# A change to a kernel

A Trainium2 kernel in Tile. Each change is traced through the code before it is run; then its result is given, and at the end why.

## The inputs

From the reference program:

~~~python
D_MODEL = 2048
BATCH = 1
SEQ = 256
DEPTH = 1
HEAD_DIM = 128
N_HEADS = D_MODEL // HEAD_DIM
N_HEADS_SB = N_HEADS // 2
N_HEADS_DIL = N_HEADS - N_HEADS_SB
D_SB = N_HEADS_SB * HEAD_DIM
D_DIL = N_HEADS_DIL * HEAD_DIM
QKV_WIDTH = 3 * (D_SB + D_DIL)
DILATED_BRANCHES = ((128, 1), (512, 4), (2048, 16))
QUERY_BLOCK = 128
D_FF = 5504
CONV_WIDTH = 3
ROPE_THETA = 10000.0
RMS_EPS = 1e-6
DEPTH_2 = 2
CHUNK = 64
Q_BLOCK = 128
MLA_HEADS = 8
QK_NOPE = 128
QK_ROPE = 64
V_HEAD = 128
Q_LORA = 512
KV_LORA = 256
MLA_WIDTH = MLA_HEADS * V_HEAD
CONV_WIDTH_2 = D_MODEL - MLA_WIDTH
CONV_GROUPS = 8
CONV_K = 31
D_FF_2 = 4 * D_MODEL
LN_EPS = 1e-5
ALPHA = (2.0 * DEPTH_2) ** 0.25
BETA = (8.0 * DEPTH_2) ** -0.25
IN_COLS = Q_LORA + KV_LORA + QK_ROPE + 2 * CONV_WIDTH_2
_drawn_inputs = setup_inputs
def setup_inputs(seed=0):
    out = dict(first_inputs(seed))
    for name, value in second_inputs(seed + 1).items():
        if name != "x":
            out[name + "_2"] = value
    return out
def setup_inputs(seed=0):
    import zlib
    import numpy as np
    out = dict(_drawn_inputs(seed))
    spreads = {}
    factors = {'conv_b': 3.392,
     'ln_in_g_2': 2.852,
     'ln_in_b_2': 2.731,
     'g_q_2': 8.0,
     'w_uq_2': 2.73,
     'g_kv_2': 8.0,
     'b_glu_2': 8.0,
     'b_dw_2': 6.101,
     'g_cln_2': 8.0,
     'b_cln_2': 8.0}
    for name, (base, spread) in spreads.items():
        noise = np.random.default_rng([zlib.crc32(name.encode()), seed]).standard_normal(out[name].shape)
        drawn = base * np.exp(spread * noise) if base else spread * noise
        out[name] = __import__('jax').numpy.asarray(drawn.astype(out[name].dtype))
    for name, factor in factors.items():
        out[name] = (out[name] * factor).astype(out[name].dtype)
    return out
~~~

## The kernel

This version passes the check below. Parts that the changes do not touch are left out, as marked.

~~~python
from contextlib import ExitStack
import numpy as np
import concourse.bass as bass
import concourse.tile as tile
from concourse import mybir
from concourse._compat import with_exitstack
F32 = mybir.dt.float32
F32R = mybir.dt.float32r
I32 = mybir.dt.int32
AF = mybir.ActivationFunctionType
ALU = mybir.AluOpType
AX = mybir.AxisListType
PSUM = bass.MemoryType.PSUM
P = 128
S = 256
D = 2048
DFF = 5504
DFF2 = 8192
RMS_EPS = 1e-6
LN_EPS = 1e-5
ALPHA = 4.0 ** 0.25
SC1 = 128 ** -0.5
SC2 = 192 ** -0.5
ROUND = 12582912.0
# ... lines 25 to 27 left out
VECS = [
# ... lines 29 to 33 left out
NV = sum(n for _, n in VECS)
NVB = -(-NV // P)
# ... lines 36 to 39 left out
    ones = np.ones((P, P))
    tri = k > q
    sbm = k < q
    def causal2(f):
        m = f(np.arange(S)[:, None], np.arange(S)[None, :])
        return np.concatenate([m[:P, :P], m[P:, :]], axis=1)
    def count(qq, kk):
        dist = qq - kk
        c = (dist <= 128).astype(np.int64) + (dist % 4 == 0) + (dist % 16 == 0)
        return np.where(dist >= 0, c, 0)
    cnt = causal2(count)
    mla = causal2(lambda qq, kk: (kk // 64) <= (qq // 64))
    inv1 = (10000.0 ** (-np.arange(0, 128, 2) / 128)).astype(np.float32)
    ang = (np.arange(S, dtype=np.float32)[:, None] * inv1[None, :]).astype(np.float64)
    cos = np.concatenate([np.cos(ang), np.cos(ang)], axis=1).reshape(2, P, 128).transpose(1, 0, 2).reshape(P, 256)
    sin = np.concatenate([-np.sin(ang), np.sin(ang)], axis=1).reshape(2, P, 128).transpose(1, 0, 2).reshape(P, 256)
    inv2 = np.broadcast_to(10000.0 ** (-np.arange(0, 64, 2) / 64), (P, 32))
    keep = [ident, ones, ones / 1024.0, np.where(mla, 0.0, -1e30), inv2]
    early = [tri, sbm, cnt, np.where(cnt > 0, 0.0, -1e30), cos, sin]
    return (np.concatenate([a.astype(np.float32) for a in keep], axis=1),
            np.concatenate([a.astype(np.float32) for a in early], axis=1))
@with_exitstack
def block_then_hybrid_kernel(ctx, tc, ins, keep, early, out, stop=99, log=None):
    nc = tc.nc
    x = ins["x"]
    cp = ctx.enter_context(tc.tile_pool(name="cp", bufs=1))
    raw_p = ctx.enter_context(tc.tile_pool(name="raw", bufs=3))
    hi_p = ctx.enter_context(tc.tile_pool(name="hi", bufs=3))
    lo_p = ctx.enter_context(tc.tile_pool(name="lo", bufs=3))
    y_p = ctx.enter_context(tc.tile_pool(name="y", bufs=12))
    w_p = ctx.enter_context(tc.tile_pool(name="w", bufs=6))
    st_p = ctx.enter_context(tc.tile_pool(name="st", bufs=24))
    acc_p = ctx.enter_context(tc.tile_pool(name="acc", bufs=5, space=PSUM))
    ms_p = ctx.enter_context(tc.tile_pool(name="ms", bufs=2, space=PSUM))
    hp_p = ctx.enter_context(tc.tile_pool(name="hp", bufs=1, space=PSUM))
    ctx.enter_context(tc.manual_schedule())
    def ytile(shape, dt, name):
        return y_p.tile(shape, dt, tag="y", name=name)
    def wtile(name="w", n=512):
        return w_p.tile([P, n], F32, tag="w", name=name)
    def stat(n=8):
        return st_p.tile([P, n], F32, tag="st", name="st")
    def bank(name="acc"):
        return acc_p.tile([P, 512], F32, tag="acc", name=name)
    def misc(name="ms"):
        return ms_p.tile([P, 512], F32, tag="ms", name=name)
    def mm(o, l, r, start, stop):
        nc.tensor.matmul(o, l, r, start=start, stop=stop)
    act = nc.scalar.activation
    stt = nc.vector.scalar_tensor_tensor
    xr = cp.tile([P, 2, D], F32, name="xr")
    kc = cp.tile([P, keep.shape[1]], F32, name="kc")
    vec = cp.tile([P, NVB * P], F32, name="vec")
    mhalf = cp.tile([P, 8], F32, name="mhalf")
    rope2 = cp.tile([P, 2, 2, 64], F32, name="rope2")
    ident = kc[:, 0:128]
    ones_row = kc[0:1, 128:256]
    mean_w = kc[:, 256:384]
    mla_m = kc[:, 384:768]
    inv2 = kc[:, 768:800]
    halfpi = cp.tile([P, 1], F32, name="halfpi")
    g0 = ytile([P, D], F32, "nat")
    nc.scalar.dma_start(out=kc[:, 0:2 * P], in_=keep[:, 0:2 * P])
    nc.scalar.dma_start(out=g0[0:1, :], in_=ins["pre_mix_gain"])
    def first_loads():
        nc.sync.dma_start(out=xr[:, 0, :], in_=x[0, 0:P, :])
        load(0)
        nc.sync.dma_start(out=xr[:, 1, :], in_=x[0, P:S, :])
        for t in range(1, LOAD):
            load(t)
        nc.sync.dma_start(out=kc[:, 2 * P:], in_=keep[:, 2 * P:])
    def spread_gain():
        for c in range(4):
            ps = misc("gps")
            mm(ps, ones_row, g0[0:1, c * 512:(c + 1) * 512], True, True)
            nc.vector.tensor_copy(gn0[:, c * 512:(c + 1) * 512], ps)
    ec = ytile([P, early.shape[1]], F32, "ec")
    ones = kc[:, 128:256]
    tri, sbm = ec[:, 0:128], ec[:, 128:256]
    dcnt, dneg = ec[:, 256:640], ec[:, 640:1024]
    cos1 = ec[:, 1024:1280].rearrange("p (t c) -> p t c", t=2)
    sin1 = ec[:, 1280:1536].rearrange("p (t c) -> p t c", t=2)
    gn0 = ytile([P, D], F32, "nat")
    vbase = {}
    stage = ytile([P, NVB, P], F32, "stage")
    r0 = 0
    vdmas = []
    for name, n in VECS:
        vbase[name] = r0
        src = ins[name]
        nd = len(src.shape)
        flat = {1: "(r p) -> r p", 2: "a (r p) -> (a r) p", 3: "a b (r p) -> (a b r) p"}[nd]
        src = src.rearrange(flat, p=P)
        done = 0
        while done < n:
            b, r = divmod(r0 + done, P)
            m = min(n - done, P - r)
            vdmas.append((stage[r:r + m, b, :], src[done:done + m, :]))
            done += m
        r0 += n
    pos_i = cp.tile([P, 2], I32, name="pos_i")
    nc.vector.memset(mhalf, -0.5)
    nc.vector.memset(halfpi, float(np.pi / 2))
    def vcol(name, i):
        c = vbase[name] + i
        return vec[:, c:c + 1]
    def load_vec(b):
        n = min(P, NV - b * P)
        ps = misc("vps")
        nc.tensor.transpose(ps[:, 0:n], stage[0:n, b, :], ident[0:n, 0:n])
        nc.vector.tensor_copy(vec[:, b * P:b * P + n], ps[:, 0:n])
    def vec_gen():
        nc.gpsimd.dma_start(out=ec, in_=early)
        for o, i in vdmas:
            nc.gpsimd.dma_start(out=o, in_=i)
        nc.gpsimd.dma_start(out=pos_i, in_=ins["positions_2"].rearrange("o (t p) -> p (o t)", p=P))
        for _ in range(12):
            yield
        for b in range(NVB):
            load_vec(b)
            yield
    def rope_tables():
        posf = stat()
        nc.vector.tensor_copy(posf[:, 0:2], pos_i)
        w = wtile("rt")
        ang, kk, r = (w[:, j * 64:(j + 1) * 64] for j in range(3))
        for t in range(2):
            nc.vector.tensor_scalar(ang[:, t * 32:(t + 1) * 32], inv2, posf[:, t:t + 1], None, ALU.mult)
        yield
        nc.vector.tensor_scalar(kk, ang, float(1 / (2 * np.pi)), ROUND, ALU.mult, ALU.add)
        nc.vector.tensor_scalar(kk, kk, ROUND, None, ALU.subtract)
        stt(r, kk, -C1, ang, ALU.mult, ALU.add)
        stt(r, kk, -C2, r, ALU.mult, ALU.add)
        stt(r, kk, -C3, r, ALU.mult, ALU.add)
        nc.vector.tensor_scalar(r, r, 3.1415925, -3.1415925, ALU.min, ALU.max)
        yield
        r3 = r.rearrange("p (t c) -> p t c", t=2)
        act(rope2[:, 1, :, 32:64], r3, AF.Sin)
        act(rope2[:, 1, :, 0:32], r3, AF.Sin, scale=-1.0)
        act(ang, r, AF.Abs)
        a3 = ang.rearrange("p (t c) -> p t c", t=2)
        act(rope2[:, 0, :, 0:32], a3, AF.Sin, scale=-1.0, bias=halfpi)
        yield
        nc.vector.tensor_copy(rope2[:, 0, :, 32:64], rope2[:, 0, :, 0:32])
        yield
    lanes = [[], [], [], [], [], [], []]
    def step_lane(n):
        ln = lanes[n]
        while ln:
            try:
                next(ln[0])
                break
            except StopIteration:
                ln.pop(0)
    owed = [0.0]
    def advance(slot, share=1.0):
        step_lane(slot)
        owed[0] = min(owed[0] + PACE[any(lanes[0:4])] * share, 2.0)
        while owed[0] >= 1.0:
            owed[0] -= 1.0
            step_lane(5)
        if slot % 2:
            step_lane(4)
            step_lane(6)
    def pause(n):
        for _ in range(n):
            yield
    def drain(*which):
        while any(lanes[w] for w in which):
            for w in which:
                step_lane(w)
    items = []
    class Item:
        bound = None
        def __init__(self, src, nk, cols, mms, begin=None, post=None, pool_lo=False):
            self.src, self.nk, self.cols, self.mms = src, nk, cols, mms
            self.begin, self.post, self.pool_lo = begin, post, pool_lo
        def load(self):
            n = self.nk * self.cols
            self.raw = raw_p.tile([P, 2048], F32, tag="raw", name="raw")
            v = self.raw[:, 0:n].rearrange("p (k c) -> p k c", k=self.nk)
            for (a, b), s in self.src:
                nc.sync.dma_start(out=v[:, :, a:b], in_=s.rearrange("(k p) c -> p k c", p=P))
        def split(self, parts):
            n = self.nk * self.cols
            if self.pool_lo:
                parts = 2
            hi = hi_p.tile([P, 2048], F32R, tag="hi", name="hi")
            lo = lo_p.tile([P, 2048], F32R, tag="lo", name="lo")
            eng = nc.gpsimd if self.pool_lo else nc.vector
            if parts == 1 or self.pool_lo:
                nc.scalar.copy(hi[:, 0:n], self.raw[:, 0:n])
            for j in range(parts):
                q = slice(j * n // parts, (j + 1) * n // parts)
                if parts > 1 and not self.pool_lo:
                    nc.scalar.copy(hi[:, q], self.raw[:, q])
                eng.tensor_sub(lo[:, q], self.raw[:, q], hi[:, q].bitcast(F32))
            self.hi = hi[:, 0:n].rearrange("p (k c) -> p k c", k=self.nk)
            self.lo = lo[:, 0:n].rearrange("p (k c) -> p k c", k=self.nk)
            self.raw = None
    LOAD, SPLIT, PACE = 5, 2, (1.0, 0.8)
    def load(t):
        if t < len(items):
            items[t].load()
    def split(t, parts=1):
        if t < len(items):
            items[t].split(parts)
    def products(t, part=None, mid=None):
        it = items[t]
        if part != 1 and it.begin:
            it.begin()
        fs = it.mms(it.hi, it.lo, part)
        for j, f in enumerate(fs):
            f()
            if part is None:
                advance(j * 4 // len(fs), it.nk * it.cols / 2048)
            if mid and j == (len(fs) - 1) // 2:
                mid()
        if part != 0:
            it.hi = it.lo = None
    def after(t):
        if items[t].post:
            items[t].post()
    def head(e, b, first=False):
        b.norm(1, 0)
        b.turn(0, 0)
        b.ready(1)
        b.turn(1, 0)
        products(e + 1, 0)
        if first:
            b.norm(0, 1)
            b.turn(0, 1)
            split(e + 2, 2)
            products(e + 1, 1)
            b.norm(1, 1)
            b.turn(1, 1)
            split(e + 3)
            load(e + 6)
            products(e + 2, 0)
        else:
            split(e + 3)
            load(e + 6)
            def mid():
                b.norm(0, 1)
                b.turn(0, 1)
            products(e + 2, 0, mid)
            b.norm(1, 1)
            def mid():
                b.turn(1, 1)
            products(e + 1, 1, mid)
        b.norm(2, 0)
        b.norm(2, 1)
        def mid():
            b.turn(2, 0)
            b.turn(2, 1)
        products(e + 2, 1, mid)
        split(e + 4)
        load(e + 7)
        b.norm(3, 0)
        b.norm(3, 1)
        split(e + 5)
        load(e + 8)
        def mid():
            b.turn(3, 0)
            b.turn(3, 1)
        products(e + 3, None, mid)
        split(e + 6)
        load(e + 9)
        products(e + 4)
        b.finish()
        after(e + 4)
    def stream(first):
        first_loads()
        spread_gain()
        first.ready(0)
        first.norm(0, 0)
        split(0, 2)
        head(-1, first, True)
        t, n = 4, len(items)
        while t < n:
            if log:
                log(t, items[t])
            load(t + LOAD)
            split(t + SPLIT)
            if t + 1 < n and items[t + 1].bound:
                e = t + 1
                b = items[e].bound
                products(t, 0)
                products(e, 0)
                items[e].post(0)
                b.ready(0)
                if e + 1 < n:
                    b.norm(0, 0)
                products(t, 1)
                products(e, 1)
                split(e + 2)
                load(e + 5)
                items[e].post(1)
                if e + 1 == n:
                    b.ready(1)
                    return
                head(e, b)
                t = e + 5
                continue
            products(t)
            after(t)
            t += 1
    def a_items(srcs, nm, aT, post, begin=None, pool_lo=False):
        st = {}
        res = []
        last = len(srcs) - 1
        for g, (src, nk) in enumerate(srcs):
            def mms(hi, lo, part, g=g, nk=nk):
                if g == 0 and part != 1:
                    st["b"] = []
                fs = []
                for m in range(nm):
                    def f(m=m):
                        if g == 0 and part != 1:
                            st["b"].append(bank())
                        b = st["b"][m]
                        a = aT(g)
                        t = slice(0, S) if part is None else slice(part * P, (part + 1) * P)
                        o = b.rearrange("p (h t) -> p h t", h=2)[:, :, t]
                        for i in range(nk):
                            c = slice(m * P, (m + 1) * P)
                            first, end = g == 0 and i == 0 and part != 1, g == last and i == nk - 1 and part != 0
                            mm(o, hi[:, i, c], a[:, i, :, t], first, False)
                            mm(o[:, 0], lo[:, i, c], a[:, i, 0, t], False, end)
                    fs.append(f)
                return fs
            res.append(Item(src, nk, nm * P, mms,
                            begin=begin if g == 0 else None,
                            post=(lambda: post(st.pop("b"))) if g == last else None, pool_lo=pool_lo))
        return res
    def b_items(srcs, cols, aT, post, begin=None, pool_lo=False, bound=None):
        st = {}
        res = []
        last = len(srcs) - 1
        for g, (src, nk) in enumerate(srcs):
            def mms(hi, lo, part, g=g, nk=nk):
                fs = []
                for tb, half in [(tb, h) for tb in (range(2) if part is None else (part,)) for h in range(2)]:
                    def f(tb=tb, half=half):
                        if g == 0 and half == 0:
                            st[tb] = bank()
                        b = st[tb][:, 0:cols]
                        a = aT(g)
                        t = slice(tb * P, (tb + 1) * P)
                        n2 = (nk + 1) // 2
                        for i in range(n2) if half == 0 else range(n2, nk):
                            first, end = g == 0 and i == 0, g == last and i == nk - 1
                            mm(b, a[:, i, 0, t], hi[:, i, :], first, False)
                            mm(b, a[:, i, 0, t], lo[:, i, :], False, False)
                            mm(b, a[:, i, 1, t], hi[:, i, :], False, end)
                    fs.append(f)
                return fs
            def done(tb=None):
                for k in range(2) if tb is None else (tb,):
                    post(k, st.pop(k))
            res.append(Item(src, nk, cols, mms, begin=begin if g == 0 else None,
                            post=done if g == last else None, pool_lo=pool_lo))
        res[-1].bound = bound
        return res
    def rows(w, c0, c1, k0, k1, step=4):
        return [([((0, c1 - c0), w[k * P:min(k + step, k1) * P, c0:c1])], min(step, k1 - k))
                for k in range(k0, k1, step)]
    def power(ms, n):
        r = stat()
        nc.gpsimd.tensor_tensor(r[:, 0:n], ms, mhalf[:, 0:n], ALU.pow)
        return r
    def rms_rstd(ss, n, width):
        t = stat()
        nc.vector.tensor_scalar(t[:, 0:n], ss, 1.0 / width, RMS_EPS, ALU.mult, ALU.add)
        return power(t[:, 0:n], n)
    def new_T(name, n):
        return [ytile([P, 4, 2, S], F32R, name) for _ in range(n)]
    def nat_vec(ap):
        t = ytile([P, D], F32, "nat")
        nc.sync.dma_start(out=t, in_=ap.partition_broadcast(P))
        return t
    def ln_stats(bn):
        mv = stat()
        nc.vector.bn_aggr(mv[:, 0:2], bn)
        t = stat()
        nc.vector.tensor_scalar(t[:, 0:1], mv[:, 1:2], LN_EPS, None, ALU.add)
        r = power(t[:, 0:1], 1)
        nc.vector.tensor_scalar(r[:, 1:2], mv[:, 0:1], r[:, 0:1], -1.0, ALU.mult, ALU.mult)
        return mv, r
    def bn_tile():
        return st_p.tile([P, 24], F32, tag="bn", name="bn")
    class Bound:
        def __init__(self, stats, gain, bias=None, cols=None):
            self.stats, self.gain, self.bias, self.cols = stats, gain, bias, cols
            self.s, self.n = {}, {}
        def ready(self, tb):
            if tb == 0:
                self.g = self.gain()
                self.b = self.bias() if self.bias else None
                hT["t"] = new_T("hT", 4)
            self.s[tb] = self.stats(tb)
        def late(self, c):
            return c >= 2 and self.cols is not None
        def norm(self, c, tb):
            cs = slice(c * 512, (c + 1) * 512)
            xc = xr[:, tb, cs]
            if self.bias:
                mv, r = self.s[tb]
                if self.late(c):
                    act(xc, xc, AF.Identity, scale=r[:, 0:1], bias=r[:, 1:2])
                else:
                    stt(xc, xc, mv[:, 0:1], self.g[:, cs], ALU.subtract, ALU.mult)
                    stt(xc, xc, r[:, 0:1], self.b[:, cs], ALU.mult, ALU.add)
                self.n[c, tb] = xc
            else:
                n = self.n[c, tb] = wtile("xn")
                if self.late(c):
                    act(n, xc, AF.Copy, scale=self.s[tb][:, 0:1])
                else:
                    stt(n, xc, self.s[tb][:, 0:1], self.g[:, cs], ALU.mult, ALU.mult)
        def turn(self, c, tb):
            src, dst = self.n.pop((c, tb)), hT["t"][c]
            t = slice(tb * P, (tb + 1) * P)
            ps = misc("tps")
            for i in range(4):
                nc.tensor.transpose(ps[:, i * P:(i + 1) * P], src[:, i * P:(i + 1) * P], ident)
            if self.late(c):
                hf = wtile("hf")
                for i in range(4):
                    g, b = self.cols(4 * c + i)
                    act(hf[:, i * P:(i + 1) * P], ps[:, i * P:(i + 1) * P], AF.Identity, scale=g, bias=b)
                h3 = hf.rearrange("p (k t) -> p k t", k=4)
                nc.vector.tensor_copy(dst[:, :, 0, t], h3)
            else:
                h3 = ps.rearrange("p (k t) -> p k t", k=4)
                nc.scalar.copy(dst[:, :, 0, t], h3)
            nc.vector.tensor_sub(dst[:, :, 1, t], h3, dst[:, :, 0, t].bitcast(F32))
        def finish(self):
            if not (self.bias and self.cols):
                return
            def gen():
                for c in (2, 3):
                    for tb in range(2):
                        xc, cs = xr[:, tb, c * 512:(c + 1) * 512], slice(c * 512, (c + 1) * 512)
                        yield
                        nc.vector.tensor_mul(xc, xc, self.g[:, cs])
                        yield
                        nc.vector.tensor_add(xc, xc, self.b[:, cs])
            lanes[6].append(gen())
    def rope(dst, src, cos, sin, nh, h, t1, t2):
        n = nh * 2 * h
        c3 = cos.rearrange("p (o c) -> p o c", o=1).to_broadcast([P, nh, 2 * h])
        s3 = sin.rearrange("p (o c) -> p o c", o=1).to_broadcast([P, nh, 2 * h])
        x3 = src.rearrange("p (n c) -> p n c", n=nh)
        a = t1[:, 0:n].rearrange("p (n c) -> p n c", n=nh)
        b = t2[:, 0:n].rearrange("p (n c) -> p n c", n=nh)
        nc.vector.tensor_mul(a, x3, c3)
        nc.vector.tensor_mul(b[:, :, 0:h], x3[:, :, h:2 * h], s3[:, :, 0:h])
        nc.vector.tensor_mul(b[:, :, h:2 * h], x3[:, :, 0:h], s3[:, :, h:2 * h])
        nc.vector.tensor_add(dst, t1[:, 0:n], t2[:, 0:n])
    def join(dst, b, scale=None):
        t = wtile("jn")
        act(t[:, 0:S], b[:, S:2 * S], AF.Copy, scale=scale or 1.0)
        if scale:
            stt(dst, b[:, 0:S], scale, t[:, 0:S], ALU.mult, ALU.add)
        else:
            nc.vector.tensor_add(dst, b[:, 0:S], t[:, 0:S])
    def head_out(on, dst, gain):
        ps = misc("ops")
        for tb in range(2):
            nc.tensor.transpose(ps[:, tb * P:(tb + 1) * P], on[:, tb * P:(tb + 1) * P], ident)
        if gain is None:
            nc.scalar.copy(dst[:, 0], ps[:, 0:S])
            nc.vector.tensor_sub(dst[:, 1], ps[:, 0:S], dst[:, 0].bitcast(F32))
        else:
            act(dst[:, 0], ps[:, 0:S], AF.Copy, scale=gain)
            stt(dst[:, 1], ps[:, 0:S], gain, dst[:, 0].bitcast(F32), ALU.mult, ALU.subtract)
    def bcast(r):
        return r.rearrange("p (t o) -> p t o", o=1).to_broadcast([P, 2, P])
    def pv(o, pT, v0, v1, den=None):
        mm(o[:, 0:P], pT[:, 0:P], v0, True, True)
        mm(o[:, P:S], pT[:, P:S], v0, True, False)
        mm(o[:, P:S], pT[:, S:384], v1, False, True)
        if den is not None:
            mm(o[:, S:S + 2], pT[:, 0:P], den, True, True)
            mm(o[:, S + 2:S + 4], pT[:, P:S], den, True, False)
            mm(o[:, S + 2:S + 4], pT[:, S:384], den, False, True)
    def p_transpose(p):
        ps, pT = misc("pps"), wtile("pT")[:, 0:384]
        for j in range(3):
            nc.tensor.transpose(ps[:, j * P:(j + 1) * P], p[:, j * P:(j + 1) * P], ident)
        nc.scalar.copy(pT, ps[:, 0:384])
        return pT
    hT = {}
    work = {}
    def sb_head(h, qk, v, dst):
        w = work["t"]
        t0, t1 = w[:, 2 * (h % 2), 0:384], w[:, 2 * (h % 2) + 1, 0:384]
        q, k = qk[:, 0:S], qk[:, S:2 * S]
        def diag(t):
            return t.rearrange("p (b q) -> p b q", q=P)[:, 0::2]
# ... lines 541 to 584 left out
    def dil_T(nat, dst, h):
        ps = misc("dps")
        for j in range(2):
            for tb in range(2):
                nc.tensor.transpose(ps[:, j * S + tb * P:j * S + (tb + 1) * P],
                                    nat[:, j, tb, h * P:(h + 1) * P], ident)
        nc.scalar.copy(dst[:, h, :], ps)
    def dil_prep(nat, dst):
        for h in range(0, 4, 2):
            dil_T(nat, dst, h)
            dil_T(nat, dst, h + 1)
            yield
# ... lines 597 to 623 left out
    def block1_qkv():
# ... lines 625 to 627 left out
        def qk_post(s, part):
            def post(b):
                if part == 0:
                    vt["sbqk", s] = ytile([P, 4, 2 * S], F32, "sbqk")
                for m in range(4):
                    join(vt["sbqk", s][:, m, part * S:(part + 1) * S], b[m], SC1 if part == 0 else None)
            return post
        def v_post(key, s, then):
            def post(tb, b):
                if s == 0 and tb == 0:
                    vt[key] = ytile([P, 2, 2, 512], F32, "v")
                nc.scalar.copy(vt[key][:, s, tb], b)
                if tb == 1:
                    then(s)
            return post
        def sb_go(s):
            if s == 0:
                work["t"] = ytile([P, 4, 512], F32, "work")
            mixT[s] = new_T("mixT", 1)[0]
            for h in range(4):
                lanes[2 * (h % 2)].append(sb_head(4 * s + h, vt["sbqk", s][:, h], vt["v"][:, s], mixT[s][:, h]))
        def dil_go(s):
            mixT[2 + s] = new_T("mixT", 1)[0]
            vt["dT", s] = ytile([P, 4, 2 * S], F32, "dT")
            drain(0, 2)
            lanes[0].append(dil_prep(vt["nat", s], vt["dT", s]))
            for h, n in ((1, 1), (2, 3), (3, 4)):
                lanes[h].append(pause(n))
            for h in range(4):
                lanes[h].append(dil_head(4 * s + h, vt["dT", s], vt["vd"][:, s], mixT[2 + s][:, h]))
        def rope_post(s, part):
            def post(tb, b):
                if part == 0 and tb == 0:
                    vt["nat", s] = ytile([P, 2, 2, 512], F32, "qk")
                rope(vt["nat", s][:, part, tb], b, cos1[:, tb], sin1[:, tb], 4, 64, wtile("r1"), wtile("r2"))
            return post
        def grp(i):
            return rows(w, i * 512, (i + 1) * 512, 0, 16)
# ... lines 666 to 673 left out
    def block1_out():
        w = ins["w_out"][0]
        f = {}
        def begin():
            f["m"] = [ytile([P, D], F32, "mix") for _ in range(2)]
            f["ss"] = stat()
        def begin_b():
            drain(0, 1, 2, 3)
            f["g"] = nat_vec(ins["post_mix_gain"][0])
            f["g2"] = nat_vec(ins["pre_ffn_gain"][0])
        def post_a(c):
            def post(tb, b):
                nc.scalar.copy(f["m"][tb][:, c * 512:(c + 1) * 512], b)
            return post
        def stats(tb):
            sq, t = stat(), stat()
            add_rms(tb, f, lambda c, xc, mc: act(mc, xc, AF.Square, accum_out=sq[:, c:c + 1]))
            nc.vector.reduce_sum(t[:, 0:1], sq[:, 0:4], AX.X)
            return rms_rstd(t[:, 0:1], 1, D)
        def grp(c, k0, k1, post, **kw):
            k = k0 // 4
            items.extend(b_items(rows(w, c * 512, (c + 1) * 512, k0, k1), 512, lambda g: mixT[k + g], post, **kw))
        for c in range(3):
            grp(c, 0, 12, post_a(c), begin=begin if c == 0 else None)
        for c in range(3):
            grp(c, 12, 16, add_post(f, c, True), begin=begin_b if c == 0 else None)
        grp(3, 0, 16, add_post(f, 3, False), bound=Bound(stats, lambda: f["g2"],
                                                     cols=lambda k: (vcol("pre_ffn_gain", k), 0.0)))
    def add_post(f, c, more):
        def post(tb, b):
            mc = f["m"][tb][:, c * 512:(c + 1) * 512]
            a = f["ss"][:, 4 * tb + c:4 * tb + c + 1]
            if more:
                nc.vector.tensor_add(mc, mc, b)
                act(wtile("sq"), mc, AF.Square, accum_out=a)
            else:
                act(wtile("sq"), b, AF.Square, accum_out=a)
                nc.vector.tensor_copy(mc, b)
        return post
    def add_rms(tb, f, each):
        t = stat()
        nc.vector.reduce_sum(t[:, 0:1], f["ss"][:, 4 * tb:4 * tb + 4], AX.X)
        r = rms_rstd(t[:, 0:1], 1, D)
        for c in range(4):
            cs = slice(c * 512, (c + 1) * 512)
            mc, xc = f["m"][tb][:, cs], xr[:, tb, cs]
            stt(mc, mc, r[:, 0:1], f["g"][:, cs], ALU.mult, ALU.mult)
            nc.vector.tensor_add(xc, xc, mc)
            each(c, xc, mc)
    yT = {}
    def block1_ffn():
# ... lines 725 to 727 left out
            def post(b):
                cols = [j0 + j for j in range(n)] + [43 + j0 + j for j in range(n)]
                ts = [wtile("c3") for _ in cols]
                us, cs = [t[:, 0:S] for t in ts], [t[:, S:2 * S] for t in ts]
                for u, k in zip(us, b):
                    nc.scalar.copy(u, k[:, S:2 * S])
                for u, k in zip(us, b):
                    nc.vector.tensor_add(u, u, k[:, 0:S])
                def gen():
                    for u, c, i in zip(us, cs, cols):
                        act(c, u, AF.Identity, scale=vcol("conv_w", 172 + i), bias=vcol("conv_b", i))
                    for d in (1, 2):
                        for u, c, i in zip(us, cs, cols):
                            stt(c[:, d:S], u[:, 0:S - d], vcol("conv_w", 86 * (2 - d) + i), c[:, d:S],
                                ALU.mult, ALU.add)
                    yield
                    ds = []
                    for j in range(n):
                        i = j0 + j - base
                        if i % 4 == 0:
                            yT[i // 4] = new_T("yT", 1)[0]
                        ds.append(yT[i // 4][:, i % 4])
                    for j in range(n):
                        act(cs[j], cs[j], AF.Gelu_apprx_tanh)
                    for j in range(n):
                        nc.vector.tensor_mul(cs[j], cs[j], cs[n + j])
                    for j in range(n):
                        nc.scalar.copy(ds[j][:, 0], cs[j])
                    for j in range(n):
                        nc.vector.tensor_sub(ds[j][:, 1], cs[j], ds[j][:, 0].bitcast(F32))
                    yield
                lanes[4].append(gen())
            return post
        def post_a(c):
            def post(tb, b):
                if tb == 0 and c == 0:
                    f["m"] = [ytile([P, D], F32, "f") for _ in range(2)]
                nc.scalar.copy(f["m"][tb][:, c * 512:(c + 1) * 512], b)
            return post
        def begin_b():
            drain(4)
            f["ss"] = stat()
            f["g"] = nat_vec(ins["post_ffn_gain"][0])
            f["gn"] = nat_vec(ins["ln_in_g_2"])
            f["bn"] = nat_vec(ins["ln_in_b_2"])
        def stats(tb):
            bn = bn_tile()
            add_rms(tb, f, lambda c, xc, mc: nc.vector.bn_stats(bn[:, 6 * c:6 * c + 6], xc))
            return ln_stats(bn)
        for part, (p0, p1) in enumerate(((0, 24), (24, 43))):
# ... lines 778 to 785 left out
            for c in range(4):
                items.extend(b_items(rows(wd, c * 512, (c + 1) * 512, p0, p1), 512, lambda g: yT[g],
                                     add_post(f, c, True) if part else post_a(c),
                                     begin=((begin_b if part else lambda: drain(4)) if c == 0 else None),
                                     bound=Bound(stats, lambda: f["gn"], lambda: f["bn"],
                                                 lambda k: (vcol("ln_in_g_2", k), vcol("ln_in_b_2", k)))
                                     if part and c == 3 else None))
    def layer(l):
        w_in, w_uq, w_ukv, w_out = (ins[n][l] for n in ("w_in_2", "w_uq_2", "w_ukv_2", "w_out_2"))
# ... lines 795 to 797 left out
        def conv_gen(p, h):
            c = v["c"]
            bk = hp_p.tile([P, 2, S], F32, tag="hp", name="hp")
# ... lines 801 to 844 left out
            def post(b):
                if p == 0:
                    v["c"] = ytile([P, 8, S], F32, "c")
                h = wtile("h").rearrange("p (e t) -> p e t", e=2)
                ts = [wtile("glu") for _ in range(2)]
                us = [ts[m % 2][:, (m // 2) * S:(m // 2 + 1) * S] for m in range(4)]
                for m in range(4):
                    nc.scalar.copy(us[m], b[m][:, S:2 * S])
                for m in range(4):
                    nc.vector.tensor_add(us[m], us[m], b[m][:, 0:S])
                def gen():
                    for e in range(2):
                        act(us[2 + e], us[2 + e], AF.Sigmoid, bias=vcol("b_glu_2", l * 16 + 8 + 2 * p + e))
                    yield
                    for e in range(2):
                        stt(h[:, e], us[e], vcol("b_glu_2", l * 16 + 2 * p + e), us[2 + e], ALU.add, ALU.mult)
                    lanes[5].append(conv_gen(p, h))
                    if p == 3:
                        lanes[5].append(cln_gen())
                    yield
                lanes[4].append(gen())
            return post
        def pairs(post):
            st = {}
            def each(tb, b):
                st[tb] = b
                if tb == 1:
                    post([st.pop(0), st.pop(1)])
            return each
# ... lines 874 to 898 left out
        def cq_post(b):
            v["cqT"] = ytile([P, 4, 2, S], F32R, "cqT")
            lanes[0].append(low_rank_T(b, 4, "g_q_2", l * 4, v["cqT"]))
# ... lines 902 to 909 left out
            def gen():
                yield
                ps = misc("krp")
                for tb in range(2):
                    nc.tensor.transpose(ps[:, tb * P:(tb + 1) * P], kr[:, tb * P:(tb + 1) * P], ident)
                nc.scalar.copy(v["rT"][:, 4], ps[:, 0:S])
                yield
            lanes[1].append(low_rank_T(b, 2, "g_kv_2", l * 2, v["ckvT"]))
            lanes[4].append(gen())
        def uq_items(s):
            st = {}
            res = []
            for g in range(2):
                def mms(hi, lo, part, g=g):
                    fs = []
                    a = lambda i: v["cqT"][:, 2 * g + i]
                    for m in range(4):
                        def f(m=m):
                            if g == 0:
                                st.setdefault("b", []).append(bank())
                            b = st["b"][m]
                            c = slice(192 * m, 192 * m + P)
                            for i in range(2):
                                first, end = g == 0 and i == 0, g == 1 and i == 1
                                mm(b, hi[:, i, c], a(i).rearrange("p h t -> p (h t)"), first, False)
                                mm(b[:, 0:S], lo[:, i, c], a(i)[:, 0], False, end)
                        fs.append(f)
                    def fr():
                        if g == 0:
                            st["r"] = bank()
                        for i in range(2):
                            h4 = hi[:, i].rearrange("p (h c) -> p h c", h=4)[:, :, P:192]
                            l4 = lo[:, i].rearrange("p (h c) -> p h c", h=4)[:, :, P:192]
                            for tb in range(2):
                                o = st["r"][:, tb * S:(tb + 1) * S]
                                t = slice(tb * P, (tb + 1) * P)
                                mm(o, a(i)[:, 0, t], h4, g == 0 and i == 0 and tb == 0, False)
                                mm(o, a(i)[:, 0, t], l4, False, False)
                                mm(o, a(i)[:, 1, t], h4, False, g == 1 and i == 1 and tb == 1)
                    fs.append(fr)
                    return fs
                def post():
                    v["QK", s] = ytile([P, 4, 2 * S], F32, "QK")
                    for m in range(4):
                        join(v["QK", s][:, m, 0:S], st["b"][m])
                    qr = wtile("qr")
                    for tb in range(2):
                        rope(qr[:, tb * S:(tb + 1) * S], st["r"][:, tb * S:(tb + 1) * S],
                             rope2[:, 0, tb], rope2[:, 1, tb], 4, 32, wtile("r1"), wtile("r2"))
                    def gen():
                        yield
                        ps = misc("qrp")
                        for pr in range(2):
                            for tb in range(2):
                                nc.tensor.transpose(ps[:, pr * S + tb * P:pr * S + (tb + 1) * P],
                                                    qr[:, tb * S + pr * P:tb * S + (pr + 1) * P], ident)
                        nc.scalar.copy(v["rT"][:, 2 * s:2 * s + 2], ps.rearrange("p (a t) -> p a t", a=2))
                        yield
                    lanes[4].append(gen())
                    st.clear()
                res.append(Item([((0, 768), w_uq[g * S:(g + 1) * S, 768 * s:768 * (s + 1)])], 2, 768, mms,
                                begin=(lambda: drain(0)) if s == 0 and g == 0 else None,
                                post=post if g == 1 else None, pool_lo=True))
            return res
        def ukv_item(s):
            def mms(hi, lo, part):
# ... lines 976 to 978 left out
                    def f(m=m):
                        b = bank()
                        c = slice(256 * m, 256 * m + P)
                        for i in range(2):
                            mm(b, hi[:, i, c], a[:, i].rearrange("p h t -> p (h t)"), i == 0, False)
                            mm(b[:, 0:S], lo[:, i, c], a[:, i, 0], False, i == 1)
                        join(v["QK", s][:, m, S:2 * S], b)
                    fs.append(f)
                for tb in range(2):
                    def f(tb=tb):
                        if s == 0 and tb == 0:
                            v["V"] = ytile([P, 2, 2, 512], F32, "V")
                        b = bank()
                        t = slice(tb * P, (tb + 1) * P)
                        for i in range(2):
                            h4 = hi[:, i].rearrange("p (h c) -> p h c", h=4)[:, :, P:S]
                            l4 = lo[:, i].rearrange("p (h c) -> p h c", h=4)[:, :, P:S]
                            mm(b, a[:, i, 0, t], h4, i == 0, False)
                            mm(b, a[:, i, 0, t], l4, False, False)
                            mm(b, a[:, i, 1, t], h4, False, i == 1)
                        nc.scalar.copy(v["V"][:, s, tb], b)
                    fs.append(f)
                return fs
            def post():
                drain(4)
                if s == 0:
                    v["heads"] = 0
                    work["t"] = ytile([P, 4, 512], F32, "work")
                mixT[s] = new_T("mixT", 1)[0]
                for h in range(4):
                    lanes[h].append(pause(h // 2))
                    lanes[h].append(mla_head(4 * s + h))
# ... lines 1011 to 1038 left out
        def acc_post(part, c):
            def post(tb, b):
                if part == 2 and c == 0:
                    v["st", tb] = bn_tile()
                xc = xr[:, tb, c * 512:(c + 1) * 512]
                if part == 0:
                    stt(xc, xc, ALPHA, b, ALU.mult, ALU.add)
                else:
                    nc.vector.tensor_add(xc, xc, b)
                if part == 2:
                    nc.vector.bn_stats(v["st", tb][:, 6 * c:6 * c + 6], xc)
            return post
        def load_gb(g, b):
            def f():
                drain(4, 5, 6)
                assert not any(lanes)
                v["gn"], v["bn"] = nat_vec(ins[g][l]), nat_vec(ins[b][l])
            return f
        stats = lambda tb: ln_stats(v["st", tb])
        def gb(n):
            return (stats, lambda: v["gn"], lambda: v["bn"],
                    lambda k: (vcol(n + "_g_2", l * 16 + k), vcol(n + "_b_2", l * 16 + k)))
        def u_items(p):
            srcs = []
            for k in range(0, 16, 4):
                kr = slice(k * P, (k + 4) * P)
                srcs.append(([((0, S), w_in[kr, 832 + p * S:832 + (p + 1) * S]),
                              ((S, 2 * S), w_in[kr, 1856 + p * S:1856 + (p + 1) * S])], 4))
            return a_items(srcs, 4, aT, u_post(p), pool_lo=p > 0)
        items.extend(u_items(0))
        items.extend(u_items(1))
        items.extend(b_items(rows(w_in, 512, 832, 0, 16), 320, aT, pairs(ckv_post), pool_lo=True))
        items.extend(b_items(rows(w_in, 0, 512, 0, 16), 512, aT, pairs(cq_post), pool_lo=True))
# ... lines 1072 to 1077 left out
        def until_heads(n):
            while v["heads"] < n:
                for k in range(4):
                    step_lane(k)
        def out_begin():
            drain(0, 1, 2, 3, 4, 6)
        def out_items(k0, k1, part, c, **kw):
            items.extend(b_items(rows(w_out, c * 512, (c + 1) * 512, k0, k1), 512, lambda g: mixT[k0 // 4 + g],
                                 acc_post(part, c), **kw))
# ... lines 1087 to 1090 left out
        for c in range(4):
            out_items(8, 16, 2, c, begin=load_gb("ln1_g_2", "ln1_b_2") if c == 0 else None,
                      bound=Bound(*gb("ln1")) if c == 3 else None)
        def up_post(i0):
            def post(b):
                d4 = yT[i0 // 4] = new_T("yT", 1)[0]
                ts = [wtile("f2") for _ in b]
                us, ys = [t[:, 0:S] for t in ts], [t[:, S:2 * S] for t in ts]
                for u, k in zip(us, b):
                    nc.scalar.copy(u, k[:, S:2 * S])
                for u, k in zip(us, b):
                    nc.vector.tensor_add(u, u, k[:, 0:S])
                def gen():
                    for u, y in zip(us, ys):
                        stt(y, u, 0.0, u, ALU.max, ALU.mult)
                    for m, y in enumerate(ys):
                        nc.scalar.copy(d4[:, m, 0], y)
                    for m, y in enumerate(ys):
                        nc.vector.tensor_sub(d4[:, m, 1], y, d4[:, m, 0].bitcast(F32))
                    yield
                lanes[4].append(gen())
            return post
        def last_out(c, tb):
            xc = xr[:, tb, c * 512:(c + 1) * 512]
            nc.sync.dma_start(out=out[0, tb * P:(tb + 1) * P, c * 512:(c + 1) * 512], in_=xc)
        class Last(Bound):
            def ready(self, tb):
                self.g, self.b = self.gain(), self.bias()
                self.s[tb] = self.stats(tb)
                for c in range(4):
                    Bound.norm(self, c, tb)
                    last_out(c, tb)
            def late(self, c):
                return False
        for part in range(2):
# ... lines 1126 to 1128 left out
            for c in range(4):
                bound = None
                if part and c == 3:
                    bound = (Last if l else Bound)(*gb("ln2"))
                items.extend(b_items(rows(w2, c * 512, (c + 1) * 512, 32 * part, 32 * part + 32), 512,
                                     lambda g: yT[g], acc_post(2 * part, c),
                                     begin=(load_gb("ln2_g_2", "ln2_b_2") if part else lambda: drain(4, 6))
                                     if c == 0 else None, bound=bound))
    block1_qkv()
    block1_out()
# ... lines 1139 to 1145 left out
    def stats0(tb):
        w = ytile([P, D], F32, "sq0")
        act(w, xr[:, tb], AF.Square, accum_out=ss0[:, tb:tb + 1])
        return rms_rstd(ss0[:, tb:tb + 1], 1, D)
# ... lines 1150 to 1156 left out
_INS = ["x", "pre_mix_gain", "post_mix_gain", "pre_ffn_gain", "post_ffn_gain", "w_in", "sb_out_gain",
# ... lines 1158 to 1160 left out
def kernel(**inputs):
# ... lines 1162 to 1165 left out
    for name in _INS:
        a = np.ascontiguousarray(inputs[name])
        arrays[f"in_{name}_dram"] = a
        ins[name] = nc.dram_tensor(f"in_{name}_dram", a.shape, mybir.dt.from_np(a.dtype), kind="ExternalInput").ap()
    cst = []
    for name, a in zip(("keep", "early"), constants()):
        a = np.ascontiguousarray(a)
        arrays[f"in_{name}_dram"] = a
        cst.append(nc.dram_tensor(f"in_{name}_dram", a.shape, F32, kind="ExternalInput").ap())
    out = nc.dram_tensor("out_0_dram", (1, S, D), F32, kind="ExternalOutput").ap()
# ... lines 1176 to 1180 left out
~~~

## The check

Each version is built for the chip and then run in the instruction-level simulator with its race detector on. The run must end, and the outputs must be finite and agree with the reference within bounds. A version can fail by a data race, a semaphore race, a deadlock, NaN or inf, wrong values, a read of memory that it has not written, or a refusal by the build. The simulator fills memory that was never written with NaN and refuses most reads of bytes that still belong to an earlier tile. Tile gives a tile its slot at its first write; tiles of one tag take their slots in the order in which the code first writes them, while other ready work may be reordered; a deadlock over slots is found when the kernel is built.

## Change 1, to the kernel above

~~~diff
--- before.py
+++ after.py
@@ -237,7 +237,7 @@
             self.hi = hi[:, 0:n].rearrange("p (k c) -> p k c", k=self.nk)
             self.lo = lo[:, 0:n].rearrange("p (k c) -> p k c", k=self.nk)
             self.raw = None
-    LOAD, SPLIT, PACE = 5, 2, (1.0, 0.8)
+    LOAD, SPLIT, SKEW, PACE = 5, 2, 3, (1.1, 0.9)
     def load(t):
         if t < len(items):
             items[t].load()
@@ -321,20 +321,23 @@
                 log(t, items[t])
             load(t + LOAD)
             split(t + SPLIT)
-            if t + 1 < n and items[t + 1].bound:
-                e = t + 1
+            e = t + SKEW - 1
+            if e < n and items[e].bound:
                 b = items[e].bound
-                products(t, 0)
-                products(e, 0)
-                items[e].post(0)
+                for k in range(t, e + 1):
+                    products(k, 0)
+                    if items[k].post:
+                        items[k].post(0)
                 b.ready(0)
                 if e + 1 < n:
                     b.norm(0, 0)
-                products(t, 1)
-                products(e, 1)
-                split(e + 2)
-                load(e + 5)
-                items[e].post(1)
+                for k in range(t, e + 1):
+                    products(k, 1)
+                    if k < e:
+                        split(k + 3)
+                        load(k + 6)
+                    if items[k].post:
+                        items[k].post(1)
                 if e + 1 == n:
                     b.ready(1)
                     return
~~~

### Trace

1. The diff, hunk by hunk.
- Hunk 1: adds `SKEW` = 3 and changes `PACE` from (1.0, 0.8) to (1.1, 0.9). It touches `owed` in `advance` and the stepping of lane 5.
- Hunk 2: the boundary branch of `stream` takes `e = t + SKEW - 1`, three items instead of two. All run `products(k, 0)`, then all run `products(k, 1)`. It touches tags "raw", "hi", "lo" (bufs=3 each), "acc" (bufs=5), the indices of `split` and `load`, and `post`.

2. Indices of `split` and `load`. The branch is entered at t = e−2. The loop top does `load(t + LOAD)` = e+3 and `split(t + SPLIT)` = e. The second loop does split(e+1), load(e+4) at k = e−2 and split(e+2), load(e+5) at k = e−1. `head(e, b)` goes on with `split(e + 3)`, `load(e + 6)` and ends with split(e+6), load(e+9). The loop resumes at t = e+5 with load(e+10), split(e+7). With e = 50: top loads 53 and splits 50, the branch splits 51, 52 and loads 54, 55, head starts at split 53, load 56. Each index comes once and in order. For the last item, `t < len(items)` turns the extra calls into nothing.

3. Can the branch be skipped? After a head, t = e+5, so the next bound item must be at least e+7. Every bound item closes four column groups of several items each, such as `rows(w2, ..., 32 * part, 32 * part + 32)` with 8 items per group. The distance is far above 7.

4. Which items join the window? `a_items` gives a `post` lambda without arguments, which `post(0)` would break.
- `grp(3, 0, 16, ...)`: 4 items, so e−2, e−1, e are g = 1, 2, 3 of one group.
- Block-1 FFN, rows 24 to 43: 5 items with nk 4, 4, 4, 4, 3, so g = 2, 3, 4.
- FFN 2: g = 5, 6, 7 of 8.
- `out_items(8, 16, 2, c)`: 2 items per group, so e−2 is g = 1 of c = 2, and e−1, e are g = 0, 1 of c = 3.
All are `b_items`, whose `done(tb=None)` accepts the token block.

5. Slots of "hi" and "lo". At the top, split(e) needs a slot while e−2 and e−1 are live. It takes the slot of e−3, whose products were all written on the previous trip: three live of three. In the second loop split(e+1) is written after `products(k, 1)` of e−2, the last reader of that slot, and split(e+2) after that of e−1. `split(e + 3)` in head follows products(e, 1) and `products(e + 1, 0)`, with e+1 and e+2 live. Does any split wait on a matmul that needs it? The matmuls of e−2, part 1 read only hi/lo(e−2), `mixT` or `yT`, and a bank. No cycle forms.

6. Slots of "raw". Loads run three ahead of splits: load(e+4) follows split(e+1), with raw e+2, e+3, e+4 live. The slot it takes is the one split(e+1) has just read.

7. PSUM banks, same-group case. `st[0]` and `st[1]` were taken at g = 0, one bank each. Each bank still sees g = 0, 1, 2, 3 in order, with `first` only at g == 0, i == 0. The Trainium skill, "PSUM — Partial Sum Buffer", states that the first-matmul flag clears the written bits of its own bank only, so running all of tb 0 before tb 1 leaves the other sum whole.

8. PSUM banks, `out_items` case. Banks A0, A1 of c = 2 are open. Part 0: e−2 finishes A0, `post(0)` reads it; e−1 takes B0 by `st[tb] = bank()`; e finishes it. Part 1 does the same with A1 and B1. At most four tiles, within bufs=5. The dicts `st` are separate per group.

9. The moved posts of c = 2. `acc_post(2, 2)` for tb = 1 now runs after `b.ready(0)` and `b.norm(0, 0)`. `ready(0)` reads `v["st", 0]`, whose columns 12 to 17 and 18 to 23 are written by the two `post(0)` calls of the first loop; c = 0 and 1 were posted earlier. `norm(0, 0)` writes `xr[:, 0, 0:512]`; the late post writes `xr[:, 1, 1024:1536]`. These are disjoint. `b.ready(1)` in head follows both `post(1)` calls, so all 24 columns of `v["st", 1]` are written.

10. The `begin` hooks. `begin` runs when `part != 1`, once per item. `load_gb` belongs to c == 0, g == 0, which is e−7 or earlier, outside the window. The window's operands were drained by `drain(4, 5, 6)`, `drain(4)` or `drain(0, 1, 2, 3)` in those hooks.

11. The lost `advance` calls. Item e−2 now runs with a `part`, so four `advance` calls go. After those drains the lanes are empty or, before block1_out's bound, lanes 4 to 6 may lag. `vcol("pre_ffn_gain", k)` needs `vec_gen`, which takes 12 + NVB steps. Lanes 4 and 6 step twice per item and lane 5 at 0.9 to 1.1 per call, over the whole QKV and output phases, so the steps available far exceed that. The line that appends `vec_gen` is left out.

12. `PACE`. With share 1: `owed` goes 1.1, 1.2, 1.3, up to the cap 2.0, so lane 5 takes a second step about every tenth call. Idle pace 0.9 steps nine calls in ten. Lane 5 only runs earlier. Can it read an unwritten `h`? `lanes[5].append(conv_gen(p, h))` follows the two `stt(h[:, e], ...)` writes, and `cln_gen` is queued behind the p = 3 generator in the same lane. The "hp" tile (bufs=1) is taken by one `conv_gen` at a time, since `step_lane` runs only `ln[0]`.

13. Slot pressure from the faster lane. `h` in tag "w" is released sooner. Tiles that `cln_gen` takes in tags "y", "w" or "ms" come earlier against the attention tiles. The bodies of `conv_gen` and `cln_gen` are left out, so that count cannot be formed. A consumer of lane 5 is protected by `drain(4, 5, 6)` in `load_gb`.

14. Slots of "y" in the window. `new_T("hT", 4)` in `ready(0)` now comes while three items still owe part 1. In block1_out they read `mixT[1..3]`, one tile more than before. Live: 3 mixT, 2 mix, 2 gains, 4 hT = 11 of 12. Block-1 FFN: 3 yT, 2 f, 3 vectors, 4 hT = 12 of 12. The hT tiles are first written in `turn`, inside head, after all part-1 products are written, so the readers that free slots precede them. FFN 2: 3 + 2 + 4 = 9.

15. Weighing. Indices, slots and banks close on printed lines. The riskiest new access is split(e+1) into the slot of hi/lo(e−2), closed by `products(k, 1)` standing before `split(k + 3)`. The remaining risk is a slot deadlock from the earlier lane 5, in lines left out. The forecast is a pass.

Verdict before the run: it passes the check (chance of passing: 80 in 100).

### Result

The version passed the check.

## Why change 1 passed

A near version read memory that it had not written, or went out of bounds:

~~~text
RuntimeError: Attempt to read data for sbuf tensor bn_11463 (id: 1149) accessed memory that's partially uninitialized
~~~

From that version to this one:

~~~diff
--- before.py
+++ after.py
@@ -325,8 +325,8 @@
             if e < n and items[e].bound:
                 b = items[e].bound
-                for k in range(t, e):
+                for k in range(t, e + 1):
                     products(k, 0)
-                products(e, 0)
-                items[e].post(0)
+                    if items[k].post:
+                        items[k].post(0)
                 b.ready(0)
                 if e + 1 < n:
@@ -337,5 +337,6 @@
                         split(k + 3)
                         load(k + 6)
-                items[e].post(1)
+                    if items[k].post:
+                        items[k].post(1)
                 if e + 1 == n:
                     b.ready(1)
~~~

The riskiest place is the LayerNorm boundary after `out_items(8, 16, 2, c)`. That call gives 2 items per column group, so with `SKEW` = 3 the window is g = 1 of c = 2, then g = 0 and g = 1 of c = 3. Item e−2 therefore carries a `post`, `acc_post(2, 2)`. The branch ends in `t = e + 5` and `continue`, so `after(t)` never runs for it.

The lines `if items[k].post: items[k].post(0)` and the same for `post(1)` run that post inside both loops. It adds the c = 2 bank into `xr` and writes `v["st", tb][:, 6 * c:6 * c + 6]`, columns 12 to 17 of the 24-column `bn` tile. Both writes precede `nc.vector.bn_aggr(mv[:, 0:2], bn)` in `b.ready(tb)`.

The near version posts only `items[e]`. Columns 12 to 17 are then never written, and `bn_aggr` reads all 24. This fits the message on `bn_11463`, "partially uninitialized". The message does not name the instruction, so that reader is likely rather than shown.

The rule comes from the code and the message: every column of `bn` must be written before it is read. At the other boundaries e−2 lies in the bound group (4, 5 or 8 items) and has no post. The pass is a simulator result; the chip was not run.

The trace in hindsight. Steps 4 and 9 decided it. Step 4 found that e−2 is g = 1 of c = 2 at the `out_items` boundary, and step 9 tied columns 12 to 17 of `v["st", tb]` to the moved posts. Step 12 has one false sentence: `PACE[any(lanes[0:4])]` picks 1.1 when lanes 0 to 3 are empty and 0.9 when any of them is busy, so 0.9 is not the idle pace. Both paces rose, so its conclusion stands. Step 11 rested on the left-out line that appends `vec_gen`, and step 13 on the left-out `conv_gen` and `cln_gen`. Step 14 counted only the tiles in printed lines and omitted the `out_items` boundary. The pass settles these doubts for this build: there was no slot deadlock from the faster lane 5 or in tag "y", and no early read of `vec`. Step 15 named the hi/lo slot as riskiest; the near version points to the posts instead.

To carry over. When a pipelined window over items is widened, list which items fall into it at every call site, using the real group sizes. Check that each item's `post` still runs before the first read of the statistics it writes.
